# A change to a kernel

A Trainium2 kernel in raw Bass. Each change is traced through the code before it is run; then its result is given, and at the end why.

## The inputs

From the reference program:

~~~python
D_MODEL = 1024
BATCH = 1
SEQ = 256
DEPTH = 2
GRID_W = 64
CTX_LEN = 256
D_MIX = 1024
HEAD_DIM = 64
EPS = 1e-6
A_GROUPS = 4
A_WIDTH = A_GROUPS * HEAD_DIM
CHUNK = 128
B_HEADS = 8
B_KV_HEADS = 2
B_GROUP = B_HEADS // B_KV_HEADS
B_WIDTH = B_HEADS * HEAD_DIM
B_KV_WIDTH = B_KV_HEADS * HEAD_DIM
Q_BLOCK = 128
ATTN_SCALE = HEAD_DIM ** -0.5
ROPE_THETA = 10000.0
HALF_ROT = HEAD_DIM // 2
ROPE_FREQS = HALF_ROT // 2
C_HEADS = 4
C_WIDTH = C_HEADS * HEAD_DIM
M_CHUNK = 128
F_BIAS_LO = 3.0
F_BIAS_HI = 6.0
SPLIT_SIZES = (A_WIDTH, A_WIDTH, A_WIDTH,
               B_WIDTH, B_KV_WIDTH, B_KV_WIDTH, B_WIDTH,
               C_WIDTH, C_WIDTH, C_WIDTH, C_WIDTH, C_WIDTH, 4 * C_HEADS)
D_IN = 3 * A_WIDTH + 2 * B_WIDTH + 2 * B_KV_WIDTH + 5 * C_WIDTH + 4 * C_HEADS
N_MIXERS = 4
N_HEADS = D_MODEL // HEAD_DIM
RMS_EPS = 1e-6
NEG_INF = -1e30
ATTN_QBLOCK = 128
MOBA_BLOCK = 256
MOBA_TOPK = 3
MOBA_QCHUNK = 32
MLA_HEADS = N_HEADS
MLA_Q_LORA = 3 * D_MODEL // 8
def setup_inputs(seed=0):
    out = dict(first_inputs(seed))
    for name, value in second_inputs(seed + 1).items():
        if name != "x":
            out[name + "_2"] = value
    return out
def setup_inputs(seed=0):
    import zlib
    import numpy as np
    out = dict(_drawn_inputs(seed))
    spreads = {}
    factors = {'b_ada': 4.994,
     'g_norm': 6.622,
     'b_s': 8.0,
     'g_q': 8.0,
     'g_k': 8.0,
     'g_head': 8.0,
     'norm_mix_2': 5.507,
     'norm_final_2': 2.846,
     'b_q_norm_2': 8.0,
     'b_kv_norm_2': 8.0,
     'ffn_conv_b_2': 3.706}
    for name, (base, spread) in spreads.items():
        noise = np.random.default_rng([zlib.crc32(name.encode()), seed]).standard_normal(out[name].shape)
        drawn = base * np.exp(spread * noise) if base else spread * noise
        out[name] = jnp.asarray(drawn.astype(out[name].dtype))
    for name, factor in factors.items():
        out[name] = (out[name] * factor).astype(out[name].dtype)
    return out
~~~

## The kernel

This version passes the check below. Parts that the changes do not touch are left out, as marked.

~~~python
from contextlib import ExitStack
import numpy as np
import concourse.bass as bass
from concourse import mybir
F32 = mybir.dt.float32
F32R = mybir.dt.float32r
ALU = mybir.AluOpType
ACT = mybir.ActivationFunctionType
AXX = mybir.AxisListType.X
P = 128
D = 1024
KD = D // P
SEQ, CTX = 256, 256
T = SEQ + CTX
TT = T // P
HD = 64
CHUNK = 2048
EPS = 1e-6
NEG = -1e30
GRID_W = 64
THETA = 10000.0
FF = 2816
NF = FF // 256
# ... lines 24 to 28 left out
    at = 0
# ... lines 30 to 36 left out
CON = {}
def _con_layout():
    at = 0
# ... lines 40 to 47 left out
def shape_constants():
    c = np.zeros((P, NCON), np.float32)
    def put(name, a, rows=slice(0, P)):
        lo, hi = CON[name]
# ... lines 52 to 61 left out
    used = (gate_row | max_row)[:, None]
# ... lines 63 to 84 left out
    inv = (np.float32(THETA) ** (-np.arange(0, 64, 2, dtype=np.float32) / 64)).astype(np.float32)
# ... lines 86 to 88 left out
    inv = (np.float32(THETA) ** (-np.arange(0, 32, 2, dtype=np.float32) / 32)).astype(np.float32)
# ... lines 90 to 112 left out
class Signals:
    def __init__(self, nc, ctx, known):
        self.nc, self.ctx, self.known = nc, ctx, known
        self.sems, self.value, self.reached, self.raiser = {}, {}, {}, {}
        self.seen, self.alias = {}, {}
    def sem(self, kind):
        if kind not in self.sems:
            self.sems[kind] = self.ctx.enter_context(self.nc.semaphore(kind))
            self.value[kind] = 0
        return self.sems[kind]
    def raises(self, key, by=1):
        sem = self.sem(key[0])
        self.value[key[0]] += by
        assert key not in self.reached, key
        self.reached[key] = self.value[key[0]]
        return sem, by
    def when(self, key):
        return self.sem(key[0]), 1 if self.known is None else self.known[key]
    def due(self, eng, *keys):
        points = []
        for key in keys:
# ... lines 134 to 137 left out
            elif key is not None:
                sem, value = self.when(key)
# ... lines 140 to 144 left out
class Use:
    def __init__(self, mem, name, n, fill, free, before):
        self.mem, self.empty = mem, before
        kind = name.rstrip("0123456789")
        self.full = (f"{kind}_filled_by_{fill}", name, n)
        self.read = {who: (f"{kind}_read_by_{who}", name, n) for who in free}
        self.freed = list(self.read.values())
class Buffer:
    def __init__(self, name, mem):
        self.name, self.mem, self.n, self.before = name, mem, 0, []
    def take(self, fill, free):
        u = Use(self.mem, self.name, self.n, fill, free, self.before)
        self.n += 1
        self.before = u.freed
        return u
class Ring:
    def __init__(self, name, mems):
        self.buffers, self.n = [Buffer(f"{name}{i}", m) for i, m in enumerate(mems)], 0
    def take(self, fill, free=("dve",)):
        self.n += 1
        return self.buffers[(self.n - 1) % len(self.buffers)].take(fill, free)
    def last_reads(self):
        return [k for b in self.buffers for k in b.before]
class Stage:
    def __init__(self, name):
        self.name = name
# ... lines 171 to 177 stand in the diff
        kdup_read, gm_mixed = [None], {}
        def sb(name, shape, dt=F32):
            return ctx.enter_context(nc.sbuf_tensor(name, shape, dt))
        X = sb("X", [P, KD, T])
        OPH, OPL = sb("OPH", [P, KD, T], F32R), sb("OPL", [P, KD, T], F32R)
        RAW, SPLIT, TILES = 3, 2, 8
# ... lines 184 to 187 left out
        V = sb("V", [P, NVEC])
        PROJ = sb("PROJ", [P, 21 * T])
# ... lines 190 to 194 left out
        TWIN = [sb(f"TILE{2 * i}", [P, 2, 512]) for i in range(TILES // 2)]
        TILE = [TWIN[i // 2][:, i % 2] for i in range(TILES)]
# ... lines 197 to 199 left out
        BS = sb("BS", [P, 2, 2, P])
        WST = sb("WST", [P, 4, P])
        MOD = sb("MOD", [P, 2, 24, 2])
# ... lines 203 to 206 left out
        EPST = sb("EPST", [P, 1])
        STATE = sb("STATE", [P, 2, 4, 2, HD + 1])
        STAT = sb("STAT", [P, 8, 2, 4])
# ... lines 210 to 236 left out
        FCOL = VA[:].rearrange("p a b c -> p (a b c)")[:, 0:4]
        ident = con_("ident")
# ... lines 239 to 286 left out
        HALF = CHUNK // 2
        def split_hi(act, upto):
            while done["hi"] < min(upto, len(split_list)):
# ... lines 290 to 295 left out
                for h in range(2):
                    part = slice(h * HALF, (h + 1) * HALF)
                    nc.scalar.activation(c.w[0][:, part], c.raw[:, part], ACT.Copy).then_inc(*raises(c.hi[h]))
                done["hi"] += 1
        def split_lo(dve, upto):
            while done["lo"] < min(upto, len(split_list)):
# ... lines 302 to 307 left out
                for h in range(2):
                    part = slice(h * HALF, (h + 1) * HALF)
                    for point in due(dve, c.hi[h]):
                        dve.wait_ge(*point)
                    nc.vector.tensor_tensor(c.w[1][:, part], c.raw[:, part], c.w[0][:, part].bitcast(F32),
                                                 ALU.subtract).then_inc(*raises(c.lo[h]))
                done["lo"] += 1
        def products(out, w, x, start, stop, skip=False):
            nc.tensor.matmul(out, w[0], x[0], start=start, stop=False, skip_group_check=skip)
            nc.tensor.matmul(out, w[0], x[1], start=False, stop=False, skip_group_check=skip)
            return nc.tensor.matmul(out, w[1], x[0], start=False, stop=stop, skip_group_check=skip)
# ... lines 319 to 323 left out
        def stage(name):
            stages.append(Stage(name))
            return stages[-1]
        LN_EXP = "natural_log_exp_and_others"
        class AdaPair:
# ... lines 329 to 334 left out
            def multiply(self, e, n):
# ... lines 336 to 343 left out
                mm.then_inc(*raises(c.used))
# ... lines 345 to 355 left out
            def add_bias(self, e):
# ... lines 357 to 368 left out
                nc.vector.tensor_tensor(made, x, bias, ALU.add).then_inc(*raises(u.read["dve"]))
# ... lines 370 to 542 left out
        def norm(name, src, nk, n, width, ready, gain, shift=None, dst=0, op_free=None, in_place=False,
                 gain_ready=None):
# ... lines 545 to 621 left out
            def act(e):
                act_sum(e)
                if not in_place:
                    act_operand(e)
# ... lines 626 to 663 left out
        def scaled_operand(name, src, nk, gain, ready, op_free, lo, dst=0, summed=None, gain_ready=None):
# ... lines 665 to 704 left out
            def act(self, e, k):
                for point in due(e, self.op_free, self.ready[k]):
                    e.wait_ge(*point)
                nc.scalar.activation(OPH[:, k, 0:self.n], self.blocks[k], ACT.Copy).then_inc(
                    *raises(("y_hi_made", self.name, k)))
            def dve(self, e, k):
                for point in due(e, self.op_free, self.ready[k], ("y_hi_made", self.name, k)):
                    e.wait_ge(*point)
                nc.vector.tensor_tensor(OPL[:, k, 0:self.n], self.blocks[k], OPH[:, k, 0:self.n].bitcast(F32),
                                        ALU.subtract).then_inc(*raises(("y_lo_made", self.name, k)))
# ... lines 715 to 780 left out
            def act(e):
                split_ahead(e, "act", first.s + 2)
                for j in jobs[s.begun:]:
                    empty_bank(e, "act", j)
            def dve(e):
                split_ahead(e, "dve", first.s + 2)
                for j in jobs[s.begun:]:
                    empty_bank(e, "dve", j)
# ... lines 789 to 796 left out
        def cols(c, k, lo, n, width=256):
# ... lines 798 to 808 left out
        def tm_parts(c, lo, n, tts, at=0, first_token=0):
# ... lines 810 to 892 left out
                def act(e):
                    for point in due(e, u.full):
                        e.wait_ge(*point)
                    nc.scalar.activation(VB[:], u.mem[:].rearrange("p (t n) -> p t n", n=P), ACT.Copy).then_inc(
                        *raises(u.read["act"]))
# ... lines 898 to 909 left out
                def dve(e):
                    for point in due(e, u.full, ("gate_b_loaded",)):
                        e.wait_ge(*point)
                    nc.vector.tensor_tensor(GATE[:], u.mem[:, 0:64].rearrange("p (t n) -> p t n", n=16),
                                            GB[:, l, :].unsqueeze(1).broadcast_to([P, TT, 16]),
                                            ALU.add).then_inc(*raises(u.read["dve"]))
# ... lines 916 to 927 left out
        class HeadNorms:
# ... lines 929 to 935 left out
            def square(self, b):
                l, (at, m, g, ready), st = self.l, self.blocks[b], stage(f"qk{self.l}_square")
                t = self.t[b] = small.take("act", ("dve",))
                def act(e):
                    for point in due(e, ready, t.empty):
                        e.wait_ge(*point)
                    nc.scalar.activation(t.mem[:, 0:m], proj(at)[:, 0, 0:m], ACT.Square).then_inc(*raises(t.full))
                st.act = act
            def scale(self, b):
# ... lines 945 to 951 left out
                def act(e):
# ... lines 953 to 955 left out
                    nc.scalar.activation(t.mem[:, 0:m], tot.mem[:, 0:m], ACT.Ln, bias=EPST[:, 0:1],
                                         scale=1.0 / HD).then_inc(*raises(tot.read["act"]))
                    for point in due(e, tot.freed):
                        e.wait_ge(*point)
                    nc.scalar.activation(t.mem[:, 0:m], t.mem[:, 0:m], ACT.Exp, scale=-0.5).then_inc(
                        *raises(("head_factor", l, b)))
                def dve(e):
                    for point in due(e, ("head_factor", l, b)):
                        e.wait_ge(*point)
                    x = proj(at)[:, 0, 0:m]
                    nc.vector.scalar_tensor_tensor(x, x, g, t.mem[:, 0:m], ALU.mult, ALU.mult).then_inc(
                        *raises(("head_scaled", l, b)))
# ... lines 968 to 1000 left out
            def rotate(self, b):
# ... lines 1002 to 1010 left out
                def dve(e):
                    for point in due(e, turned.full):
                        e.wait_ge(*point)
                    nc.vector.tensor_tensor(t.mem[:, 0:SEQ], turned.mem[:, 0:SEQ], con_("sin1"), ALU.mult).then_inc(
                        *raises(turned.read["dve"]))
                    nc.vector.tensor_tensor(x, x, con_("cos1"), ALU.mult).then_inc(*tick("dve"))
                    for point in due(e, turned.freed):
                        e.wait_ge(*point)
# ... lines 1019 to 1024 stand in the diff
                self.name, self.parts, self.v, self.ready, self.v_ready = name, parts, v, ready, v_ready
                self.turned_by, self.masked_by, self.lo = turned_by, masked_by, lo
                self.S, self.E, self.T, self.O, self.full = {}, {}, {}, {}, {}
                self.twin = twin[1]
            def take_step(self, n):
                what, p = n
                if what == "score":
                    self.S[p] = [b.take("pe", ("act",)) for b in banks[2:4]]
                    self.E[p] = [b.take("act", ("pe",)) for b in tile.buffers[2 * (p % 4):2 * (p % 4) + 2]]
# ... lines 1034 to 1041 left out
            def block(self, k):
                return self.O[k].freed
            def pe_step(self, e, n):
                what, p = n
                if what == "score":
# ... lines 1047 to 1049 left out
                    for i, heads in enumerate(pairs_):
                        for b in range(2):
                            at, n = (0, P) if b == 0 else (P, SEQ)
                            for r, (q, k) in enumerate(heads):
                                mm = nc.tensor.matmul(self.S[p][r].mem[:, at:at + n], q[:, b * P:(b + 1) * P], k[:, 0:n],
                                                      start=i == 0 and b == 0,
                                                      stop=i == len(pairs_) - 1 and self.masked_by == "dve",
                                                      skip_group_check=True)
                                if i == len(pairs_) - 1 and b and self.masked_by == "dve":
                                    mm.then_inc(*raises(self.S[p][r].full))
                    if self.masked_by == "pe":
                        for point in due(e, ("mask_blocks_set",)):
                            e.wait_ge(*point)
                        for r in range(2):
                            own = self.S[p][r].mem.rearrange("p (a b) -> p a b", b=2 * P)[:, :, 0:P]
                            nc.tensor.matmul(own, MASK[0], MASK[1].unsqueeze(1).broadcast_to([P, 2, P]), start=False,
                                             stop=True, skip_group_check=True).then_inc(*raises(self.S[p][r].full))
# ... lines 1067 to 1074 left out
                if what == "weigh":
                    for point in due(e, self.full[p], self.O[p].empty, self.v_ready(p)):
                        e.wait_ge(*point)
                    for at, n, kb in ((0, SEQ, 0), (SEQ, P, 1)):
                        for r in range(2):
                            rows = slice(64 * r, 64 * r + 64)
                            mm = nc.tensor.matmul(self.O[p].mem[rows, SEQ - n:SEQ], self.v(kb, 2 * p + r),
                                                  self.E[p][r].mem[:, at:at + n], start=kb == 0, stop=kb == 1,
                                                  skip_group_check=True)
# ... lines 1084 to 1086 left out
            def dve_step(self, e, what, p):
# ... lines 1088 to 1098 left out
                if what == "norm":
                    for point in due(e, self.S[p][1].read["act"]):
                        e.wait_ge(*point)
                    nc.vector.reciprocal(STAT[:, p, 1, 0:4], STAT[:, p, 1, 0:4]).then_inc(
# ... lines 1103 to 1105 left out
                if what == "out":
# ... lines 1107 to 1109 left out
                    nc.vector.tensor_tensor(OPL[:, p, self.lo:self.lo + SEQ], o.mem[:, 0:SEQ],
                                            OPH[:, p, self.lo:self.lo + SEQ].bitcast(F32), ALU.subtract).then_inc(
                        *raises(o.read["dve"]))
            def act_step(self, e, what, p):
                if what == "exp":
                    for b, (at, n) in enumerate(((0, P), (P, SEQ))):
                        for r in range(2):
# ... lines 1117 to 1119 left out
                            nc.scalar.activation(self.E[p][r].mem[:, at:at + n], self.S[p][r].mem[:, at:at + n], ACT.Exp,
                                                 bias=STAT[:, p, 0, i:i + 1], accum_out=STAT[:, p, 1, i:i + 1]).then_inc(
# ... lines 1122 to 1124 left out
                if what == "out":
# ... lines 1126 to 1128 left out
                    nc.scalar.activation(OPH[:, p, self.lo:self.lo + SEQ], o.mem[:, 0:SEQ], ACT.Copy).then_inc(
# ... lines 1130 to 1135 left out
            def pool_step(self, e, n):
                what, p = n
                if what == "norm":
                    for point in due(e, ("sum_inverted", self.name, p)):
                        e.wait_ge(*point)
                    for r in range(2):
                        for b, (at, n) in enumerate(((0, P), (P, SEQ))):
                            x, i = self.E[p][r].mem[:, at:at + n], 2 * b + r
                            nc.gpsimd.tensor_tensor(x, x, STAT[:, p, 1, i:i + 1].broadcast_to([P, n]), ALU.mult).then_inc(
                                *raises(("p_normed", self.name, p, r) if b else ("p_part_normed", self.name, p, r)))
        class HeadPairs:
# ... lines 1147 to 1168 left out
            def scores(self, e, j):
# ... lines 1170 to 1172 left out
                for r, h, rows in self.heads(j):
                    nc.tensor.matmul(self.S[j][r].mem[:, 0:nkb * P], proj(QB + p)[rows, 0, c0:c0 + P],
                                     KDUP[rows, h // 4, kb0 * P:(kb0 + nkb) * P], start=True,
                                     stop=True).then_inc(*raises(self.S[j][r].full))
# ... lines 1177 to 1213 left out
            def exps(self, e, j):
                n = self.blocks[j][3] * P
                if j >= 8:
                    e.wait_ge(*when(("p_normed", self.name, j - 8, 1)))
                for r in range(2):
                    for point in due(e, self.E[j][r].empty, ("neg_max", self.name, j, r)):
                        e.wait_ge(*point)
                    nc.scalar.activation(self.E[j][r].mem[:, 0:n], self.S[j][r].mem[:, 0:n], ACT.Exp,
                                         bias=STAT[:, j % 8, 0, r:r + 1],
                                         accum_out=STAT[:, j % 8, 1, r:r + 1]).then_inc(
                        *raises(self.S[j][r].read["act"]))
            def invert(self, e, j):
                for point in due(e, self.S[j][1].read["act"]):
                    e.wait_ge(*point)
                nc.vector.reciprocal(STAT[:, j % 8, 1, 0:2], STAT[:, j % 8, 1, 0:2]).then_inc(
# ... lines 1229 to 1317 left out
                def act(e):
                    e.wait_ge(*when(("v_centred", l)))
                    for i in range(self.nh):
                        for point in due(e, self.sq[i].empty):
                            e.wait_ge(*point)
                        nc.scalar.activation(self.sq[i].mem[:].rearrange("p (t g d) -> p t g d", t=2, d=HD),
                                             AV[:, 2 * i:2 * i + 2], ACT.Square).then_inc(*raises(self.sq[i].full))
                def dve(e):
                    for i in range(self.nh):
                        for point in due(e, self.sq[i].full):
                            e.wait_ge(*point)
                        nc.vector.tensor_reduce(self.var[:, 8 * i:8 * i + 8],
                                                self.sq[i].mem[:].rearrange("p (g d) -> p g d", d=HD), AXX,
                                                ALU.add).then_inc(*raises(self.sq[i].read["dve"]))
# ... lines 1332 to 1334 left out
                def act(e):
                    nc.scalar.preload_act_table_set(LN_EXP)
                    for point in due(e, self.sq[-1].freed, ("eps_set",)):
                        e.wait_ge(*point)
                    nc.scalar.activation(self.var, self.var, ACT.Ln, bias=EPST[:, 0:1], scale=1.0 / HD).then_inc(
                        *raises(("v_log", l)))
                    e.wait_ge(*when(("v_log", l)))
                    nc.scalar.activation(self.var, self.var, ACT.Exp, scale=-0.5).then_inc(*raises(("v_rstd", l)))
                def dve(e):
                    e.wait_ge(*when(("v_rstd", l)))
                    nc.vector.tensor_tensor(self.groups, self.groups, spread(self.var, ng, HD), ALU.mult).then_inc(
                        *raises(("v_normed", l)))
# ... lines 1347 to 1404 left out
                def act(e):
                    nc.scalar.preload_act_table_set(LN_EXP)
                    e.wait_ge(*when(("forget_abs", l)))
                    nc.scalar.activation(LF[:, 1], LF[:, 0], ACT.Exp).then_inc(*raises(("forget_exp", l)))
                    e.wait_ge(*when(("forget_exp", l)))
                    e.wait_ge(*when(("ones_set",)))
                    nc.scalar.activation(LF[:, 2], LF[:, 1], ACT.Ln, bias=ONES[:, 0:1]).then_inc(
                        *raises(("forget_log", l)))
# ... lines 1413 to 1426 left out
                def act(e):
                    for j in range(2):
                        for point in due(e, kb[j].full, ("keys_weighed", l - 1, 2) if l else None):
                            e.wait_ge(*point)
                        nc.scalar.activation(KTM[:, :, 2 * j:2 * j + 2, :],
                                             kb[j].mem[:].rearrange("p (t h d) -> p t h d", t=TT, d=HD), ACT.Copy,
                                             scale=HD ** -0.5).then_inc(*raises(kb[j].read["act"]))
# ... lines 1434 to 1535 left out
                def act(e):
                    nc.scalar.preload_act_table_set(LN_EXP)
                    e.wait_ge(*when(("decay_args", l)))
                    nc.scalar.activation(DW[:], DW[:], ACT.Exp).then_inc(*raises(("decays", l)))
# ... lines 1540 to 1574 left out
                def dve(e):
                    for point in due(e, nb.full):
                        e.wait_ge(*point)
                    x = nb.mem[:, 0:32].rearrange("p (d c) -> p d c", d=2)
                    nc.vector.tensor_tensor(two(IG[:, 1]), x, two(CUM[:, 0]), ALU.subtract).then_inc(*tick("dve"))
                    nc.vector.tensor_tensor(two(IG[:, 0]), x, self.before, ALU.add).then_inc(*raises(nb.read["dve"]))
                def act(e):
                    nc.scalar.preload_act_table_set(LN_EXP)
                    for point in due(e, nb.freed):
                        e.wait_ge(*point)
                    nc.scalar.activation(IG[:], IG[:], ACT.Exp).then_inc(*raises(("inter_weights", l)))
# ... lines 1586 to 1669 left out
                def dve(e):
                    for d, mask in ((0, "up"), (1, "low")):
                        for point in due(e, u.D[d].full, u.e[d].empty, ("constants_loaded",)):
                            e.wait_ge(*point)
                        nc.vector.tensor_tensor(u.e[d].mem[:].rearrange("p (h t) -> p h t", t=P),
                                                u.D[d].mem[:].rearrange("p (h t) -> p h t", t=P),
                                                con_(mask).unsqueeze(1).broadcast_to([P, 4, P]), ALU.add).then_inc(
                            *raises(u.D[d].read["dve"]))
                def act(e):
                    nc.scalar.preload_act_table_set(LN_EXP)
                    for d in range(2):
                        for point in due(e, u.D[d].freed):
                            e.wait_ge(*point)
                        nc.scalar.activation(u.e[d].mem[:], u.e[d].mem[:], ACT.Exp).then_inc(
                            *raises(("chunk_weights", l, tt, d)))
# ... lines 1685 to 1759 left out
        class RecurrentOut:
# ... lines 1761 to 1770 left out
                def act(e):
                    for point in due(e, self.last):
                        e.wait_ge(*point)
                    for j in range(2):
                        for point in due(e, self.sq[j].empty):
                            e.wait_ge(*point)
                        nc.scalar.activation(self.sq[j].mem[:, 0:n], self.h[j], ACT.Square).then_inc(
                            *raises(self.sq[j].full))
                def dve(e):
                    for j in range(2):
                        for point in due(e, self.sq[j].full):
                            e.wait_ge(*point)
                        nc.vector.tensor_reduce(self.r[:, ng * j:ng * (j + 1)],
                                                self.sq[j].mem[:, 0:n].rearrange("p (g d) -> p g d", d=HD), AXX,
                                                ALU.add).then_inc(*raises(self.sq[j].read["dve"]))
                st.act, st.dve = act, dve
            def scale(self):
# ... lines 1788 to 1796 left out
                def dve(e):
                    e.wait_ge(*when(("h_rstd", l)))
                    for j in range(2):
                        x = self.h[j].rearrange("p (g d) -> p g d", d=HD)
                        nc.vector.tensor_tensor(x, x, spread(self.r[:, ng * j:ng * (j + 1)], ng, HD),
                                                ALU.mult).then_inc(*raises(("h_normed", l, j)))
# ... lines 1803 to 1818 left out
                def dve(e):
                    for j in range(2):
                        for point in due(e, self.bank[j].full, ("c_gates", l, j)):
                            e.wait_ge(*point)
                        z = proj(CZ + j)[:, 0, 0:n]
                        nc.vector.scalar_tensor_tensor(z, self.bank[j].mem[:, 0:n], vec("g_head", 2 * l + j), z,
                                                       ALU.mult, ALU.mult).then_inc(*raises(self.bank[j].read["dve"]))
# ... lines 1826 to 1902 left out
            def act(e):
                first.split_first(e, "act")
                for what, n in plan:
                    what.step(e, "act", n)
            def dve(e):
                first.split_first(e, "dve")
                for what, n in plan:
                    what.step(e, "dve", n)
# ... lines 1911 to 1915 left out
        def moba_qkv(op_block, columns_ready, lo):
# ... lines 1917 to 1919 left out
            for name, c in zip(QKV_ORDER, take(QKV)):
                i = 4 * "qkv".index(name[0]) + int(name[1])
                if i < 8:
                    who = "act"
                    scale = HD ** -0.5 if i < 4 else 1.0
                    jobs += fm_jobs(c, SEQ, who, lambda e, u, t, v, i=i, who=who, scale=scale: copy_out(who, view[:, 2 * i:2 * i + 2, :], v, scale=scale).then_inc(*raises(u.read[who])), lo)
                else:
                    def evict_v(e, u, i=i):
                        for point in due(e, columns_ready):
                            e.wait_ge(*point)
                        for t in range(2):
                            nc.scalar.activation(values[:, t, (i - 8) * 256:(i - 7) * 256],
                                                 u.mem[:, 256 * t:256 * (t + 1)], ACT.Copy,
                                                 scale=FCOL[:, t:t + 1]).then_inc(*raises(u.read["act"] if t else ("moba_v_half_copied", i)))
# ... lines 1934 to 1941 left out
        def rotate(name, n_groups, group, nb, lhsT, cos, sin, ready, tables_ready=None):
# ... lines 1943 to 1985 left out
        def ffn(l, ready, op_free, lo, hidden):
            total = SquareSum(f"ffn{l}", x_block, KD)
            operand = scaled_operand(f"ffn{l}", x_block, KD, lambda k: vec("norm_ffn", KD * l + k), ready, op_free,
                                     lo, summed=total)
            op_block = operand.block
            r = factor(0)
            HH = [OPH[:, 2 * i:2 * i + 2, hidden:hidden + SEQ] for i in range(2)]
            HL = [OPL[:, 2 * i:2 * i + 2, hidden:hidden + SEQ] for i in range(2)]
# ... lines 1994 to 1997 left out
            acc = [b.take("pe", ("dve",)) for b in banks[4:8]]
# ... lines 1999 to 2011 left out
            def wide(e, u, ch):
                for point in due(e, u.empty, ch.lo):
                    e.wait_ge(*point)
                for t in range(2):
                    if t == 1 and ch is first:
                        total.add(e, range(6, KD))
                    for k in range(KD):
                        for point in due(e, op_block(k)):
                            e.wait_ge(*point)
                        mm = products(u.mem[:, t * SEQ:(t + 1) * SEQ], cols(ch, k, t * P, P), op(k, lo, SEQ), k == 0,
                                      k == KD - 1)
                mm.then_inc(*raises(u.full))
            def narrow(e, c, ch):
                for point in due(e, ch.lo, ("h_hi_made", l, c), ("h_lo_made", l, c)):
                    e.wait_ge(*point)
                if c == 0:
                    for point in due(e, [a.empty for a in acc]):
                        e.wait_ge(*point)
                for f in range(KD):
                    for t in range(2):
                        mm = products(acc[f // 2].mem[:, (f % 2) * SEQ:(f % 2 + 1) * SEQ],
# ... lines 2033 to 2038 stand in the diff
                for what, c, ch in order:
                    if what == "gate":
# ... lines 2041 to 2048 stand in the diff
                split_hi(e, first.s + 2)
                inverse_root(e, f"ffn{l}", r, total.tot.mem[:, 0:SEQ], 1.0 / D, total.full, total.tot.read["act"])
                for c in range(NF):
# ... lines 2052 to 2055 left out
                    for b in range(2):
                        nc.scalar.activation(t1[c].mem[:, b * SEQ:(b + 1) * SEQ],
                                                  pad[c % 2][:, b, 2:SEQ + 2], ACT.Identity,
                                                  bias=vec("conv_b", 22 * l + j + b),
                                                  scale=vec("conv_w", 66 * l + 44 + j + b)).then_inc(*raises(("newest_tap", l, c) if b else ("tap_made", l, c)))
                    split_hi(e, by["up", c].s + 3)
                    e.wait_ge(*when(("conv_done", l, c)))
                    nc.scalar.activation(t1[c].mem[:], t1[c].mem[:], ACT.Gelu).then_inc(*raises(("gelu_made", l, c)))
                    for point in due(e, t2[c].full):
                        e.wait_ge(*point)
                    if c >= 2:
# ... lines 2067 to 2072 stand in the diff
                    nc.vector.memset(pad[i][:, :, 0:2], 0.0).then_inc(*raises(("pads_zeroed", l, i)))
                split_lo(e, first.s + 2)
                for c in range(NF):
                    j = 2 * c
# ... lines 2077 to 2085 left out
                    for tap in (1, 0):
# ... lines 2087 to 2095 left out
                        if tap:
                            e.wait_ge(*when(("older_tap", l, c, 1)))
# ... lines 2098 to 2103 left out
                    nc.vector.tensor_tensor(t2[c].mem[:], t1[c].mem[:], t2[c].mem[:], ALU.mult).then_inc(*raises(t2[c].full))
                    e.wait_ge(*when(("h_hi_made", l, c)))
                    if c >= 2:
                        e.wait_ge(*when(("down_added", l, c - 2)))
# ... lines 2108 to 2115 stand in the diff
                g[c].freed[:] = [("gate_scaled", l, c)]
# ... lines 2117 to 2122 stand in the diff
            return s
        def lat(i):
            m = (AV if i < 4 else KTM)[:].rearrange("p a b c -> p (a b c)")
            return m[:, (i % 4) * SEQ:(i % 4 + 1) * SEQ]
        def mla_latent(op_block, lo):
            jobs = []
            for i, c in zip((2, 1, 0), take(LAT)):
# ... lines 2130 to 2133 left out
                jobs += fm_jobs(c, SEQ, "act", evict, lo)
# ... lines 2135 to 2173 left out
        def mla_v(columns_ready):
            c, = take(1)
            jobs = []
            for half in range(2):
                for tt in range(2):
                    parts = [(c, lambda m: m[:], 2, lambda k, tt=tt, half=half: (
                        op(3 + k, tt * P, P), cols(c, k, 512 * half, 512, 1024)))]
                    def evict_v(e, u, tt=tt, half=half):
                        for point in due(e, columns_ready):
                            e.wait_ge(*point)
                        nc.scalar.activation(V3[:, tt, 512 * half:512 * half + 512], u.mem[:], ACT.Copy,
                                             scale=FCOL[:, 2 + tt:3 + tt]).then_inc(*raises(u.read["act"]))
# ... lines 2186 to 2197 left out
            def dve(e):
                for point in due(e, bank.full, t.empty):
                    e.wait_ge(*point)
                nc.vector.tensor_tensor(t.mem[:, 0:SEQ], bank.mem[:, 0:SEQ], con_("sinm"), ALU.mult).then_inc(
                    *raises(bank.read["dve"]))
# ... lines 2203 to 2217 left out
        for i, at in enumerate(((None, area[0]), (area[1], area[2]), (area[3], area[4]), (None, None))):
            scale = take(1, False, at=at[0])
# ... lines 2220 to 2224 left out
        for l in range(2):
# ... lines 2226 to 2361 left out
            sp = SplitOperand(f"y{l}", [proj(b)[:, 0, 0:m] for b in
# ... lines 2363 to 2401 left out
        def plain_norm(name, gains, k0, ready, op_free, in_place=False):
            return norm(name, x_block, KD, SEQ, D, ready, lambda v, k: vec(gains, k0 + k), op_free=op_free,
                        in_place=in_place)
        low, high = 0, SEQ
        class Extra:
# ... lines 2407 to 2414 left out
                todo = self.acts if who == "act" else self.dves
                if n in todo:
                    todo[n](e)
# ... lines 2418 to 2428 stand in the diff
                operand.dve(e)
                split_lo(e, operand.ahead)
                rest_dve(e)
            s.act, s.dve, s.pe = act, dve, lambda e: total.add(e, range(6))
        sum1 = SquareSum("first_final", x_block, KD)
# ... lines 2434 to 2437 left out
        def first_final_act(e):
            for i, name in enumerate(("ident", "low")):
                nc.scalar.activation(MASK[i], con_(name), ACT.Copy).then_inc(
                    *raises(("mask_blocks_set",) if i else ("mask_ident_set",)))
            inverse_root(e, "first_final", factor(0), sum1.tot.mem[:, 0:SEQ], 1.0 / D, sum1.full, sum1.tot.read["act"])
# ... lines 2443 to 2461 left out
        def mix0_dve(e):
# ... lines 2463 to 2465 left out
            e.wait_ge(*when(("mix0_factor",)))
# ... lines 2467 to 2474 left out
        at = CausalPairs("moba", [lambda p, r: (qkv.qk[rows(r), p, :], qkv.qk[rows(r), 8 + p, :])],
                         lambda b, h: qkv.v[:, b, h * HD:(h + 1) * HD],
                         lambda p: [rt.ready[p // 2], rt.ready[4 + p // 2]], lambda p: qkv.v_ready[p // 2],
                         "act", "dve", low)
# ... lines 2479 to 2485 left out
        W = lambda i, ks: [(beside, (i, ks))]
# ... lines 2487 to 2500 left out
        ff = ffn(0, wo.block, qkv.used, high, low)
# ... lines 2502 to 2524 left out
            def act(e):
                for total, operand, ks in which:
                    for k in ks:
                        for point in due(e, operand.ready(k)):
                            e.wait_ge(*point)
                        total.square(e, k)
                    operand.act(e, ks)
            def dve(e):
                for total, operand, ks in which:
                    operand.dve(e, ks)
            return act, dve
        def latent_dve(total, out):
            def dve(e):
                for point in due(e, total.full, sumx.tot.read["dve"]):
                    e.wait_ge(*point)
                width = KV_LORA if total is sumkv else Q_LORA
                nc.vector.scalar_tensor_tensor(out, total.tot.mem[:, 0:SEQ], 1.0 / width, factor(1), ALU.mult,
                                               ALU.add).then_inc(*raises(total.tot.read["dve"]))
# ... lines 2543 to 2562 left out
        kind = {"K": mk, "Q": mq, "V": mv}
# ... lines 2564 to 2569 left out
        given = {n: mq[i].u.freed for job, i in job_of.items() for n in job}
# ... lines 2571 to 2574 left out
        at = CausalPairs("mla", [lambda p, r: (QN[rows(r), block_of[f"n{p}"], :], KN[rows(r), p, :]),
                                 lambda p, r: (QN[few_rows(p, r), block_of[f"r{p // 2}"], :], lat(5)[few_rows(p, r)])],
                         lambda b, h: V3[:, b, h * HD:(h + 1) * HD],
                         lambda p: [given[f"n{p}"], rq.ready[p // 2], mk[p // 2].u.freed, ("shared_key_given",)],
                         lambda p: [mv[2 * (p // 4) + t].u.freed for t in range(2)], "dve", "pe", high)
# ... lines 2580 to 2582 left out
        full = lambda what, i: [(what, ("fill", i)), (what, ("act", i)), (what, ("dve", i))]
# ... lines 2584 to 2590 left out
        W = lambda i, ks: [(beside, (i, ks))]
# ... lines 2592 to 2600 left out
                sc(7), mx(7), ex(7), tu(5), tk(5), W(1, range(0, 2)), n_(7), we(4), ou(4), W(0, range(3, 4)),
                tu(6), tk(6), W(1, range(2, 4)), we(5), ou(5), W(0, range(4, 5)), tu(7), tk(7), W(1, range(4, 5)),
                we(6), ou(6), W(0, range(5, 6)), we(7), ou(7), W(1, range(5, 6)), W(0, range(6, 8)), W(0, None),
                W(1, range(6, 8)), W(1, None)]
# ... lines 2605 to 2611 stand in the diff
        def _(sp):
            sp.dma_start(V[:], vecs).then_inc(*raises(("vecs_loaded",), 16))
            lo_, hi_ = CON["ident"][0], CON["cond_rows"][1]
            for j in range(KD // 2):
                sp.dma_start(X[:, 2 * j:2 * j + 2, :], x_in[:, 2 * j:2 * j + 2, :]).then_inc(
                    *raises((f"x{j}_loaded", 0), 16))
            sp.dma_start(C[:, lo_:hi_], con[:, lo_:hi_]).then_inc(*raises(("ident_loaded",), 16))
            for c in chunks:
                if c.before is not None:
                    for point in due(sp, c.before.lo if c.before.split else c.before.used):
                        sp.wait_ge(*point)
                sp.dma_start(c.raw[:], stream[c.i]).then_inc(*raises(c.loaded, 16))
                if c.i == 9:
                    sp.dma_start(GWF, gate_w).then_inc(*raises(("gate_w_loaded",), 16))
                    sp.dma_start(GB[:], gate_b).then_inc(*raises(("gate_b_loaded",), 16))
                if c.i == 10:
                    sp.dma_start(C[:, hi_:], con[:, hi_:]).then_inc(*raises(("constants_loaded",), 16))
                if c.i == 11:
                    sp.dma_start(WST[:], w_s[0]).then_inc(*raises(("w_s_loaded", 0), 16))
                    sp.dma_start(BS[:], b_s).then_inc(*raises(("b_s_loaded",), 16))
                if c.i == 2 * ADA + IN + OUT + IN - 1:
# ... lines 2633 to 2642 stand in the diff
                if s.pe:
                    s.pe(pe)
        @block.scalar
# ... lines 2646 to 2649 left out
        @block.vector
# ... lines 2651 to 2654 left out
        @block.gpsimd
        def _(pool):
            for s in stages:
                if s.pool:
                    s.pool(pool)
    return sg.reached
# ... lines 2661 to 2670 stand in the diff
    def fm(v):
        return v.reshape(-1, P).T
    def blocks(w, cols):
        k, n = w.shape
        c = w.reshape(k // P, P, n // cols, cols).transpose(2, 1, 0, 3)
        return c.reshape(n // cols, P, -1)
# ... lines 2677 to 2694 left out
    def ffn_chunks(l):
        part = {"gate": blocks(a["ffn_w_gate_2"][l], 256), "up": blocks(a["ffn_w_up_2"][l], 256),
                "down": a["ffn_w_down_2"][l].reshape(NF, 2, P, D).transpose(0, 2, 1, 3).reshape(NF, P, -1)}
        return np.stack([part[what][c] for what, c in ffn_order()])
# ... lines 2699 to 2712 left out
    pieces = {
        "b_ada": fm(a["b_ada"].reshape(-1)), "g_norm": fm(a["g_norm"].reshape(-1)), "g_final": fm(a["g_final"]),
        "norm_mix": fm(a["norm_mix_2"].reshape(-1)), "norm_ffn": fm(a["norm_ffn_2"].reshape(-1)),
        "norm_final": fm(a["norm_final_2"]), "q_norm": fm(a["b_q_norm_2"][0]), "kv_norm": fm(a["b_kv_norm_2"][0]),
        "g_head": fm(a["g_head"].reshape(-1)), "conv_b": fm(a["ffn_conv_b_2"].reshape(-1)),
        "conv_w": fm(a["ffn_conv_w_2"].reshape(-1)),
        "cond": np.concatenate([fm(a["c"].reshape(-1)), fm(a["c_ctx"])], 1),
# ... lines 2720 to 2722 left out
    b_s = a["b_s"].reshape(2, 2, 2, 1, P)
    return {
        "stream": np.concatenate(s),
        "vecs": np.concatenate([pieces[n] for n in VEC], 1),
        "con": shape_constants(),
        "x_in": x.T.reshape(KD, P, T).transpose(1, 0, 2),
        "gate_w": a["w_in"][:, :, IN * 256:].reshape(2, KD, P, 16).transpose(2, 0, 1, 3),
# ... lines 2730 to 2735 stand in the diff
    from concourse.bass_utils import run_bass_kernel_spmd
    known = _program_into(bacc.Bacc("TRN2", target_bir_lowering=False, num_devices=1), None)
    nc = bacc.Bacc("TRN2", target_bir_lowering=False, num_devices=1)
# ... lines 2739 to 2742 stand in the diff
~~~

## The check

Each version is built for the chip and then run in the instruction-level simulator with its race detector on. The run must end, and the outputs must be finite and agree with the reference within bounds. A version can fail by a data race, a semaphore race, a deadlock, NaN or inf, wrong values, a read of memory that it has not written, or a refusal by the build. The simulator fills memory that was never written with NaN and refuses most reads of bytes that still belong to an earlier tile. The race detector takes semaphore waits and drains, with what follows from them, as order. Queue order serves between TensorE's matmuls and transposes, except in the row-tile case below; on another engine it does not order a compute instruction's write after an earlier compute instruction's read, whatever the distance. It also counts as data races, when nothing orders them, two engines on one PSUM bank and 32-partition quadrant, reads included; two matmuls from different row tiles of one tiling mode into one bank and quadrant; and two Pool instructions in which different Q7 cores both read or both write the same 16 partitions, the cores being counted from each operand's start partition. A wait on an engine's compute instruction covers its earlier compute instructions. Most reads of SBUF or PSUM bytes last written under another tensor's name are refused, padding included.

## Change 1, to the kernel above

~~~diff
--- before.py
+++ after.py
@@ -171,7 +171,7 @@
         self.pe = self.act = self.dve = self.pool = None
 class Piece:
     pass
-def program(nc, known, stream, vecs, con, x_in, gate_w, gate_b, b_s, w_s, out):
+def program(nc, known, stream, vecs, con, x_in, gate_w, gate_b, b_s, w_s, last_gain, out):
     with ExitStack() as ctx:
         sg = Signals(nc, ctx, known)
         raises, when, due, alias = sg.raises, sg.when, sg.due, sg.alias
@@ -1019,6 +1019,7 @@
                     e.wait_ge(*ticked("dve"))
                     nc.vector.tensor_tensor(x, x, t.mem[:, 0:SEQ], ALU.add).then_inc(*raises(t.read["dve"]))
                 st.pe, st.dve = pe, dve
+        GAIN_ROW, ROWS = PROJ[:, 0:D], [PROJ[:, D + 512 * i:D + 512 * (i + 1)] for i in range(4)]
         MASK = [GWH[:, i].rearrange("p k n -> p (k n)") for i in range(2)]
         class CausalPairs:
             def __init__(self, name, parts, v, ready, v_ready, turned_by, masked_by, lo):
@@ -2033,6 +2034,27 @@
                                       tuple(w[:, t * D + f * P:t * D + (f + 1) * P] for w in ch.w),
                                       (HH[c % 2][:, t, :], HL[c % 2][:, t, :]),
                                       c == 0 and t == 0 and f % 2 == 0, c == NF - 1 and t == 1, skip=True)
+                    if c == NF - 1 and f in (1, 3, 5):
+                        mm.then_inc(*raises(("sum_given", l, f // 2)))
+                mm.then_inc(*raises(ch.used))
+            def by_token(e, c, ch):
+                if c == 0:
+                    for point in due(e, [a.empty for a in acc]):
+                        e.wait_ge(*point)
+                    for i, a in enumerate(acc):
+                        for k in range(4):
+                            nc.tensor.matmul(a.mem[:, k * P:(k + 1) * P], X[:, 4 * (i % 2) + k, P * (i // 2):P * (i // 2) + P],
+                                             ident, start=k == 0, stop=False, skip_group_check=True)
+                for point in due(e, ch.lo, ("h_hi_made", l, c), ("h_lo_made", l, c)):
+                    e.wait_ge(*point)
+                for i, a in enumerate(acc):
+                    for t in range(2):
+                        at, tokens = t * D + 512 * (i % 2), slice(P * (i // 2), P * (i // 2) + P)
+                        w = tuple(w[:, at:at + 512] for w in ch.w)
+                        mm = products(a.mem[:], (HH[c % 2][:, t, tokens], HL[c % 2][:, t, tokens]), w, False,
+                                      c == NF - 1 and t == 1, skip=True)
+                    if c == NF - 1 and i < 3:
+                        mm.then_inc(*raises(("sum_given", l, i)))
                 mm.then_inc(*raises(ch.used))
             def pe(e):
                 total.add(e, range(6))
@@ -2041,8 +2063,10 @@
                         wide(e, g[c], ch)
                     elif what == "up":
                         wide(e, up[c], ch)
+                    elif l == 0:
+                        narrow(e, c, ch)
                     else:
-                        narrow(e, c, ch)
+                        by_token(e, c, ch)
             def act(e):
                 operand.act(e)
                 nc.scalar.preload_act_table_set(LN_EXP)
@@ -2067,6 +2091,7 @@
                         e.wait_ge(*when(("down_added", l, c - 2)))
                     nc.scalar.activation(HH[c % 2], two(t2[c].mem), ACT.Copy).then_inc(*raises(("h_hi_made", l, c)))
                     split_hi(e, by["up", c].s + 4)
+                nc.scalar.preload_act_table_set(LN_EXP)
             def dve(e):
                 operand.dve(e)
                 for i in range(2):
@@ -2108,8 +2133,9 @@
                     nc.vector.tensor_tensor(HL[c % 2], two(t2[c].mem), HH[c % 2].bitcast(F32),
                                                  ALU.subtract).then_inc(*raises(("h_lo_made", l, c)))
                     split_lo(e, by["up", c].s + 4)
-                e.wait_ge(*when(("down_added", l, NF - 1)))
-                for i, a in enumerate(acc):
+                for i, a in enumerate(acc if l == 0 else ()):
+                    for point in due(e, given[i]):
+                        e.wait_ge(*point)
                     x = X[:, 2 * i:2 * i + 2, 0:SEQ]
                     nc.vector.tensor_tensor(x, two(a.mem), x, ALU.add).then_inc(*raises(a.read["dve"]))
             for c in range(NF):
@@ -2117,6 +2143,8 @@
                 t1[c].freed[:] = [t2[c].full]
                 t2[c].freed[:] = [("h_lo_made", l, c)]
             s.pe, s.act, s.dve = pe, act, dve
+            given = [("sum_given", l, i) for i in range(3)] + [("down_added", l, NF - 1)]
+            s.acc, s.given = acc, given
             s.block = lambda k: acc[k // 2].freed
             s.used = [("down_added", l, NF - 1)]
             s.operand_used = [up[NF - 1].full]
@@ -2418,11 +2446,47 @@
             def pool_step(self, e, n):
                 if n in self.pools:
                     self.pools[n](e)
+        def row_norm(ff):
+            s = stage("last_norm")
+            part, bias, inv = (STAT[:, i, 0, 0:4] for i in range(3))
+            def act(e):
+                for point in due(e, ("eps_set",)):
+                    e.wait_ge(*point)
+                for i, a in enumerate(ff.acc):
+                    for point in due(e, ff.given[i], tile.buffers[i].before):
+                        e.wait_ge(*point)
+                    nc.scalar.activation(TILE[i], a.mem[:], ACT.Square, accum_out=part[:, i:i + 1]).then_inc(
+                        *raises(("row_squares", i)))
+                    if i % 2:
+                        t = i // 2
+                        for point in due(e, ("row_bias", t), ("row_squares", i)):
+                            e.wait_ge(*point)
+                        nc.scalar.activation(inv[:, t:t + 1], part[:, i:i + 1], ACT.Ln, bias=bias[:, t:t + 1],
+                                             scale=1.0 / D).then_inc(*raises(("row_log", t)))
+                        e.wait_ge(*when(("row_log", t)))
+                        nc.scalar.activation(inv[:, t:t + 1], inv[:, t:t + 1], ACT.Exp, scale=-0.5).then_inc(
+                            *raises(("row_factor", t)))
+            def dve(e):
+                for t in range(2):
+                    e.wait_ge(*when(("row_squares", 2 * t)))
+                    nc.vector.tensor_scalar(bias[:, t:t + 1], part[:, 2 * t:2 * t + 1], 1.0 / D, EPS, ALU.mult,
+                                            ALU.add).then_inc(*raises(("row_bias", t)))
+                    for point in due(e, ("row_factor", t), ("last_gain_loaded",)):
+                        e.wait_ge(*point)
+                    for i in (2 * t, 2 * t + 1):
+                        for point in due(e, ("row_squares", i)):
+                            e.wait_ge(*point)
+                        nc.vector.scalar_tensor_tensor(ROWS[i], ff.acc[i].mem[:], inv[:, t:t + 1],
+                                                       GAIN_ROW[:, 512 * (i % 2):512 * (i % 2) + 512], ALU.mult,
+                                                       ALU.mult).then_inc(*raises(("rows_normed", i)))
+            s.act, s.dve = act, dve
+            return s
         def normalised_stage(name, operand, total, rest_act, rest_dve):
             s = stage(name)
             def act(e):
+                if name == "first_final":
+                    nc.scalar.preload_act_table_set(LN_EXP)
                 operand.act(e)
-                nc.scalar.preload_act_table_set(LN_EXP)
                 split_hi(e, operand.ahead)
                 rest_act(e)
             def dve(e):
@@ -2605,7 +2669,7 @@
         plan = [item for items in plan for item in items]
         in_turn(mla, plan, la)
         ff = ffn(1, wo.block, mj.used, low, high)
-        last = plain_norm("last_norm", "norm_final", 0, ff.block, None, in_place=True)
+        last = row_norm(ff)
         assert len(chunks) == N_CHUNKS, len(chunks)
         block = ctx.enter_context(nc.Block())
         @block.sync
@@ -2633,10 +2697,15 @@
                     for point in due(sp, gm_mixed[0]):
                         sp.wait_ge(*point)
                     sp.dma_start(WST[:], w_s[1]).then_inc(*raises(("w_s_loaded", 1), 16))
-            for point in due(sp, last.ready):
+            for point in due(sp, [at.S[7][r].full for r in range(2)]):
                 sp.wait_ge(*point)
-            sp.dma_start(out, X[:, :, 0:SEQ]).then_inc(*raises(("out_stored", 0), 16))
-            sp.wait_ge(*when(("out_stored", 0)))
+            sp.dma_start(GAIN_ROW, last_gain).then_inc(*raises(("last_gain_loaded",), 16))
+            for i in range(4):
+                sp.wait_ge(*when(("rows_normed", i)))
+                sp.dma_start(out[i // 2, :, 512 * (i % 2):512 * (i % 2) + 512], ROWS[i]).then_inc(
+                    *raises(("out_stored", i), 16))
+            for i in range(4):
+                sp.wait_ge(*when(("out_stored", i)))
         @block.tensor
         def _(pe):
             for s in stages:
@@ -2661,10 +2730,11 @@
 _SHAPES = {
     "stream": (N_CHUNKS, P, CHUNK), "vecs": (P, NVEC), "con": (P, NCON), "x_in": (P, KD, T),
     "gate_w": (P, 2, KD, 16), "gate_b": (P, 2, 16), "b_s": (P, 2, 2, P), "w_s": (2, P, 4, P),
+    "last_gain": (P, D),
 }
 def _program_into(nc, known):
     args = [nc.dram_tensor(f"in_{n}", s, F32, kind="ExternalInput").ap() for n, s in _SHAPES.items()]
-    out = nc.dram_tensor("out_0", (P, KD, SEQ), F32, kind="ExternalOutput").ap()
+    out = nc.dram_tensor("out_0", (SEQ // P, P, D), F32, kind="ExternalOutput").ap()
     return program(nc, known, *args, out)
 def lay_out(i):
     a = {k: np.asarray(v) for k, v in i.items()}
@@ -2730,6 +2800,7 @@
         "gate_b": np.broadcast_to(a["b_gates"][None], (P, 2, 16)),
         "b_s": np.broadcast_to(b_s, (2, 2, 2, HD, P)).reshape(2, 2, P, P).transpose(2, 0, 1, 3),
         "w_s": a["w_s"].transpose(0, 3, 1, 2),
+        "last_gain": np.broadcast_to(a["norm_final_2"], (P, D)),
     }
 def kernel(**inputs):
     import concourse.bacc as bacc
@@ -2739,4 +2810,4 @@
     _program_into(nc, known)
     arrays = {f"in_{n}": np.ascontiguousarray(v) for n, v in lay_out(inputs).items()}
     r = run_bass_kernel_spmd(nc, [arrays], core_ids=[0])
-    return r.results[0]["out_0"].transpose(2, 1, 0).reshape(1, SEQ, D)
+    return r.results[0]["out_0"].reshape(1, SEQ, D)
~~~

### Trace

1. Hunks in order.
- `program` takes a new `last_gain`.
- `GAIN_ROW` = PROJ columns 0:1024 and `ROWS[i]` = PROJ 1024+512i, four of them, ending at 3072.
- `narrow` raises `("sum_given", l, 0..2)` at the last `c`. The new `by_token` works on the four `acc` banks, X, `ident`, HH/HL and `ch.w`.
- `pe` picks `narrow` for l = 0 and `by_token` for l = 1.
- `act` of the ffn ends with a table preload.
- `dve` adds to X only for l = 0, bank by bank, behind `given[i]`.
- `s.acc` and `s.given` are set.
- `row_norm` is new, on STAT, TILE0..3 and ROWS. The preload in `normalised_stage` moves.
- `last = row_norm(ff)`.
- SP loads the gain, then makes four stores on kind `out_stored`.
- The DRAM shapes, the host array and the final reshape change.

2. `by_token`, c = 0. For i = 0, k = 0: out `a.mem[:, 0:128]`, lhsT `X[:, 0, 0:128]`, rhs `ident`. This gives X transposed, tokens on partitions. `start=k == 0` clears the bits of the 2 KiB bank over all four quadrants, and k = 1..3 find clear bits and overwrite, as the Trainium skill's PSUM page describes. For i = 3 the columns are blocks 4..7 and tokens 128..255. All products then use start False, so they add to the residual. Bank i holds tokens 128(i//2) onward and features 512(i%2) onward.

3. Weights: `at = t * D + 512 * (i % 2)`, at most 1024+512, ending at 2048 = CHUNK. The host lays down-chunks as (P, 2, D), so row t*128+p of chunk c agrees with `HH[c % 2][:, t, tokens]`. `products` forms HH·Wh, HH·Wl and HL·Wh, the same three terms with the operands swapped. Output [128, 512] fp32 is exactly one bank.

4. Is X final when PE reads it as the residual? `wide` for gate 0 waits `op_block(k)` for all eight k before `by_token` runs. Those operands are made from X after `wo.block`, and for l = 1 the DVE add over `acc` is now empty, so nothing writes X later. `ident`: PE's mla scores wait `mask_blocks_set`, which ACT raises after copying `ident`. Both reads are ordered.

5. `narrow`, l = 0, c = NF-1 = 10: f = 1 completes both halves of bank 0 and raises `sum_given` 0; f = 3 and 5 do the same for banks 1 and 2; f = 7 raises `ch.used`. No matmul carries two increments. DVE reads bank 0 while PE writes bank 1, which is no collision. The X write after `given[i]` follows all operand readers, since PE consumed those operands. `given` is assigned after `dve` is defined but before it is called, and it is local to `ffn`.

6. `acc` uses in l = 1 promise `read["dve"]`, which is now never raised. Does anything wait on it? The old consumer was `plain_norm(... ff.block ...)`, which is removed; `row_norm` waits `ff.given`. No printed line takes these banks afterwards.

7. `row_norm`. ACT i = 0: waits given 0 and `tile.buffers[0].before`, squares bank 0 into TILE[0] and accumulates into part 0. PE is then on bank 1 or later. DVE waits `row_squares` 0 and forms bias = part0/D + EPS. ACT i = 1: squares, waits `row_bias` 0 and its own `row_squares` 1, then takes Ln(part1/D + bias). Together that is ln(mean + eps). `row_log` separates Ln from Exp. DVE reads banks 0 and 1 only after `row_squares` 0 and 1, so ACT and DVE never share a bank. t = 1 repeats on banks 2 and 3, with given[3] = `down_added`. The waits form no cycle.

8. STAT reuse: `part`, `bias`, `inv` are `STAT[:, 0..2, 0, :]`, last read by ACT as the Exp bias. PE's weighing follows those exponentials and the ffn follows the weighing, so `ff.given` covers them. TILE0..3: t1's freed key is `t2.full` and t2's is `h_lo_made`, both raised after the reads.

9. The gain load into PROJ 0:1024. SP waits both `at.S[7][r].full`, raised by the mask matmuls that follow the last score matmuls. The binding of QN, KN and V3 is left out. Twelve blocks of 256 (eight n, four r) would be 3072 columns, which agrees with the end of ROWS, and scores are then the last readers. DVE writes ROWS only after `last_gain_loaded`, so it inherits that order. The printed lines raise no conflict; the layout itself is unseen. There is no cycle either: SP reaches the gain load after the last stream chunk, which needs nothing from `row_norm`.

10. Operands: `scalar_tensor_tensor` has one PSUM tensor, one SBUF tensor and a [P, 1] SBUF scalar, all from partition 0; legal. The store `out[i//2, :, 512*(i%2):...]` matches ROWS[i], and `reshape(1, SEQ, D)` gives token = 128t + p.

11. Table preloads: LN_EXP follows the last Gelu in both ffn stages; `first_final` keeps its own. This affects when a table is loaded and nothing else.

12. The stores. `raises(("out_stored", i), 16)` keys its semaphore by `key[0]`, so all four DMAs raise one semaphore, with recorded values 16, 32, 48, 64. SP between stores waits only `rows_normed`, a DVE event; it never waits for store i before issuing store i+1. Then `sp.wait_ge(*when(("out_stored", i)))` runs four times, with 16, 32, 48 and 64, when all four have been issued.

13. Can different increments meet the wait for 16? The Trainium skill's DMA page says completion is not FIFO per issuing engine, and that two DMAs in flight on one semaphore can fill each other's count. So store 1 can supply what the wait for 16 attributes to store 0; 32 and 48 are likewise ambiguous, and only 64 is unambiguous. Does the pacing by DVE order the completions? No: `rows_normed` i+1 comes after DVE work, not after store i has landed, and ROWS[i+1] is a different buffer.

14. How do the other DMAs avoid this? The X loads use `f"x{j}_loaded"` as kind, one semaphore per DMA in flight, and `gate_w_loaded` and `gate_b_loaded` are separate. `w_s_loaded` is shared by two loads, but the second waits on `gm_mixed`. The old store was alone on `out_stored`. The four stores are therefore the one printed place with several unordered DMA increments and intermediate waits on one semaphore.

15. Weighing: arithmetic, banks and buffer reuse close on printed waits, except the unseen PROJ layout. The remaining fault is step 12's. Final data would be right, since the wait for 64 covers everything, but the waits for 16, 32 and 48 can be met by different increments on any schedule. The forecast is a semaphore race on `out_stored`; some doubt remains over whether the detector treats one queue's DMA increments as ordered.

Verdict before the run: it fails with a semaphore race (chance of passing: 35 in 100).

### Result

The version failed with a semaphore race.

~~~text
SemaphoreRace: SP (I-499) waits for semaphore $124 out_stored >= 16, which can be met by SP (I-490) (incremented it to 16) and also by SP (I-496) (incremented it to 64): on hardware the wait may pass after either.
~~~

## Why change 1 failed

Another version passed the same check. Against the failing version:

~~~diff
--- before.py
+++ after.py
@@ -2703,9 +2703,9 @@
             for i in range(4):
                 sp.wait_ge(*when(("rows_normed", i)))
                 sp.dma_start(out[i // 2, :, 512 * (i % 2):512 * (i % 2) + 512], ROWS[i]).then_inc(
-                    *raises(("out_stored", i), 16))
+                    *raises((f"out{i}_stored", 0), 16))
             for i in range(4):
-                sp.wait_ge(*when(("out_stored", i)))
+                sp.wait_ge(*when((f"out{i}_stored", 0)))
         @block.tensor
         def _(pe):
             for s in stages:
~~~

`Signals` keys a semaphore by `key[0]`, so `raises(("out_stored", i), 16)` puts all four stores on one semaphore, with recorded values 16, 32, 48 and 64. Between stores SP waits only for `("rows_normed", i)`, a DVE event; nothing waits for store i before store i+1 is issued. Then `sp.wait_ge(*when(("out_stored", i)))` runs with 16, 32, 48, 64 while all four may be in flight.

The message names the first of these waits, `out_stored >= 16`: I-490 brings the count to 16, yet I-496 (likely the last store), which brings it to 64, can also meet it. The Trainium skill's DMA page says completion is not FIFO per issuing engine and that DMAs sharing a semaphore can fill each other's count. That the checker refuses such an ambiguous wait comes from the message.

The repair, `raises((f"out{i}_stored", 0), 16)` with the matching wait, gives each store its own semaphore, so each wait of 16 has one meaning. That cures the race.

On a chip, four full DMAs add 64, and the last wait asks for 64, after which SP does nothing more. By the code, the early waits guard no reuse, so the ambiguity itself harms nothing there; only the checker objects. Not run on a chip.

The trace in hindsight. The forecast was right. Step 12 decided it: one semaphore, values 16 to 64, and no wait on a store between stores; step 13 tied that to completion order.

Step 9 rested on left-out lines: the binding of QN in PROJ was inferred from a count of twelve blocks of 256, 3072 columns, and those of KN and V3 were unseen. Step 6 spoke for printed lines only.

The result settles step 15's doubt: the detector does not take increments from one issuing queue as ordered. The repaired version keeps the PROJ rows and the unraised `acc` reads and passes the same check, so neither fails there.

To carry over. When one DMA becomes several under one semaphore name, check whether each later DMA's increment is ordered, directly or through another engine, after the earlier ones' increments or after the wait that counts only those; if neither holds, a wait below the full total can be met by another DMA's increments.
